# Reordered opening of the expert step sequence in the MoE layer: how the big-expert and small-expert streams are interleaved

A Trainium2 kernel in Tile, reviewed for correctness before it was run.

## The reference

~~~python
import jax, jax.numpy as jnp
from jax import lax
import numpy as np
D_MODEL = 1024
BATCH = 1
SEQ = 256
DEPTH = 2
RWKV_HEADS = 8
RWKV_HEAD_DIM = 64
RWKV_WIDTH = RWKV_HEADS * RWKV_HEAD_DIM
DECAY_LORA = 64
AAA_LORA = 64
GATE_LORA = 128
RWKV_GN_EPS = 64e-5
RWKV_COLS = 3 * RWKV_WIDTH + DECAY_LORA + AAA_LORA + GATE_LORA
CONF_WIDTH = 256
CONF_CONV_WIDTH = 31
CONF_COLS = 2 * CONF_WIDTH
SHORT_WIDTH = 256
SHORT_CONV_WIDTH = 3
SHORT_COLS = 3 * SHORT_WIDTH
N_BRANCHES = 3
GATE_COLS = N_BRANCHES * D_MODEL
IN_COLS = RWKV_COLS + CONF_COLS + SHORT_COLS + GATE_COLS
D_FF = 2816
N_EXPERTS = 8
TOP_K = 2
EXPERT_FF = 2816
MOE_BLOCK = 256
LN_EPS = 1e-5
kernel_name = "hybrid_rwkv7_conformer_shortconv_moe_deepnorm"
def _layernorm(x, g, b, eps=LN_EPS):
    xf = x.astype(jnp.float32)
    mu = jnp.mean(xf, axis=-1, keepdims=True)
    var = jnp.mean(jnp.square(xf - mu), axis=-1, keepdims=True)
    return ((xf - mu) * lax.rsqrt(var + eps) * g + b).astype(x.dtype)
def _causal_depthwise_conv(x, w):
    width, ch = w.shape
    return lax.conv_general_dilated(
        x, w[:, None, :].astype(x.dtype), window_strides=(1,), padding=[(width - 1, 0)],
        dimension_numbers=("NWC", "WIO", "NWC"), feature_group_count=ch)
def _rwkv7_scan(r, decay, k, v, kk, a):
    bn, _, h, n = r.shape
    def step(state, inp):
        r_t, w_t, k_t, v_t, kk_t, a_t = inp
        sa = jnp.einsum("bhvk,bhk->bhv", state, -kk_t)
        state = (state * w_t[:, :, None, :]
                 + sa[..., None] * (kk_t * a_t)[:, :, None, :]
                 + v_t[..., None] * k_t[:, :, None, :])
        out = jnp.einsum("bhvk,bhk->bhv", state, r_t)
        return state, out
    xs = tuple(jnp.moveaxis(t, 1, 0) for t in (r, decay, k, v, kk, a))
    s0 = jnp.zeros((bn, h, n, n), jnp.float32)
    _, out = lax.scan(step, s0, xs)
    return jnp.moveaxis(out, 0, 1)
def _rwkv7_branch(p, mu, w0, w2, a0, a2, g2, k_k, k_a, r_k, ln_g, ln_b, w_o):
    bn, s, _ = p.shape
    H, N, W = RWKV_HEADS, RWKV_HEAD_DIM, RWKV_WIDTH
    f32 = jnp.float32
    p_prev = jnp.pad(p, ((0, 0), (1, 0), (0, 0)))[:, :-1]
    p = p + (p_prev - p) * mu
    cuts = [W, 2 * W, 3 * W, 3 * W + DECAY_LORA, 3 * W + DECAY_LORA + AAA_LORA]
    r, k, v, pw, pa, pg = jnp.split(p, cuts, axis=-1)
    w = -jax.nn.softplus(-(w0 + jnp.tanh(pw) @ w2).astype(f32)) - 0.5
    decay = jnp.exp(-jnp.exp(w))
    a = jax.nn.sigmoid((a0 + pa @ a2).astype(f32))
    g = jax.nn.sigmoid(pg) @ g2
    heads = lambda t: t.reshape(bn, s, H, N)
    k = k.astype(f32)
    kk = heads(k * k_k)
    kk = kk / jnp.maximum(jnp.sqrt(jnp.sum(kk * kk, axis=-1, keepdims=True)), 1e-12)
    k = k * (1.0 + (a - 1.0) * k_a)
    r4, k4, v4 = heads(r.astype(f32)), heads(k), heads(v.astype(f32))
    o = _rwkv7_scan(r4, heads(decay), k4, v4, kk, heads(a))
    mean = jnp.mean(o, axis=-1, keepdims=True)
    var = jnp.mean(jnp.square(o - mean), axis=-1, keepdims=True)
    o = (o - mean) * lax.rsqrt(var + RWKV_GN_EPS) * ln_g.reshape(H, N) + ln_b.reshape(H, N)
    o = o + jnp.sum(r4 * k4 * r_k, axis=-1, keepdims=True) * v4
    o = (o.reshape(bn, s, W) * g).astype(p.dtype)
    return o @ w_o
def _conformer_conv_branch(p, dw, dw_b, ln_g, ln_b, w_o):
    u = p[..., :CONF_WIDTH] * jax.nn.sigmoid(p[..., CONF_WIDTH:])
    u = _causal_depthwise_conv(u, dw) + dw_b
    u = jax.nn.silu(_layernorm(u, ln_g, ln_b))
    return u @ w_o
def _short_conv_branch(p, dw, w_o):
    gb, gc, h = jnp.split(p, 3, axis=-1)
    return (gb * _causal_depthwise_conv(gc * h, dw)) @ w_o
def _hybrid_mixer(x, w_in, rwkv_mu, rwkv_w0, rwkv_w2, rwkv_a0, rwkv_a2, rwkv_g2, rwkv_k_k,
                  rwkv_k_a, rwkv_r_k, rwkv_ln_g, rwkv_ln_b, rwkv_w_o, conf_dw, conf_dw_b,
                  conf_ln_g, conf_ln_b, conf_w_o, short_dw, short_w_o, w_out):
    p = x @ w_in
    c1 = RWKV_COLS
    c2 = c1 + CONF_COLS
    c3 = c2 + SHORT_COLS
    p_rwkv, p_conf, p_short, p_gate = jnp.split(p, [c1, c2, c3], axis=-1)
    y_a = _rwkv7_branch(p_rwkv, rwkv_mu, rwkv_w0, rwkv_w2, rwkv_a0, rwkv_a2, rwkv_g2,
                        rwkv_k_k, rwkv_k_a, rwkv_r_k, rwkv_ln_g, rwkv_ln_b, rwkv_w_o)
    y_b = _conformer_conv_branch(p_conf, conf_dw, conf_dw_b, conf_ln_g, conf_ln_b, conf_w_o)
    y_c = _short_conv_branch(p_short, short_dw, short_w_o)
    g_a, g_b, g_c = jnp.split(jax.nn.sigmoid(p_gate), N_BRANCHES, axis=-1)
    return (g_a * y_a.astype(x.dtype) + g_b * y_b + g_c * y_c) @ w_out
def _swiglu(x, w_gate, w_up, w_down):
    return (jax.nn.silu(x @ w_gate) * (x @ w_up)) @ w_down
def _moe_swiglu(x, w_router, w_gate, w_up, w_down):
    bn, s, d = x.shape
    xf = x.reshape(-1, d)
    n_tok = xf.shape[0]
    logits = (xf @ w_router).astype(jnp.float32)
    top_logit, top_idx = lax.top_k(logits, TOP_K)
    top_w = jax.nn.softmax(top_logit, axis=-1)
    n_assign = n_tok * TOP_K
    expert = top_idx.reshape(-1).astype(jnp.int32)
    token = jnp.repeat(jnp.arange(n_tok, dtype=jnp.int32), TOP_K)
    weight = top_w.reshape(-1)
    order = jnp.argsort(expert)
    s_expert, s_token, s_weight = expert[order], token[order], weight[order]
    counts = jnp.bincount(expert, length=N_EXPERTS).astype(jnp.int32)
    starts = jnp.cumsum(counts) - counts
    padded = ((counts + MOE_BLOCK - 1) // MOE_BLOCK) * MOE_BLOCK
    pad_ends = jnp.cumsum(padded)
    pad_starts = pad_ends - padded
    rank = jnp.arange(n_assign, dtype=jnp.int32) - starts[s_expert]
    dest = pad_starts[s_expert] + rank
    n_rows = (-(-n_assign // MOE_BLOCK) + N_EXPERTS) * MOE_BLOCK
    n_blocks = n_rows // MOE_BLOCK
    row_token = jnp.zeros((n_rows,), jnp.int32).at[dest].set(s_token)
    row_weight = jnp.zeros((n_rows,), jnp.float32).at[dest].set(s_weight)
    block_start = jnp.arange(n_blocks, dtype=jnp.int32) * MOE_BLOCK
    block_expert = jnp.minimum(jnp.searchsorted(pad_ends, block_start, side="right"),
                               N_EXPERTS - 1)
    xb = xf[row_token].reshape(n_blocks, MOE_BLOCK, d)
    def expert_block(args):
        xs, e = args
        return (jax.nn.silu(xs @ w_gate[e]) * (xs @ w_up[e])) @ w_down[e]
    yb = lax.map(expert_block, (xb, block_expert))
    y_rows = yb.reshape(n_rows, d) * row_weight[:, None].astype(x.dtype)
    out = jnp.zeros_like(xf).at[row_token].add(y_rows)
    return out.reshape(bn, s, d)
def setup_inputs(seed: int = 0) -> dict:
    key = jax.random.key(seed)
    ks = jax.random.split(key, 40)
    L = DEPTH
    n_dense = (DEPTH + 1) // 2
    n_moe = DEPTH // 2
    beta = (8.0 * DEPTH) ** -0.25
    D, W = D_MODEL, RWKV_WIDTH
    def nrm(k, shape, scale):
        return jax.random.normal(k, shape, jnp.float32) * scale
    w0_base = -6.0 + 5.0 * (jnp.arange(W, dtype=jnp.float32) / (W - 1)) ** 0.9
    return {
        "x": nrm(ks[0], (BATCH, SEQ, D), 1.0),
        "w_in": nrm(ks[1], (L, D, IN_COLS), D ** -0.5),
        "rwkv_mu": jax.random.uniform(ks[2], (L, RWKV_COLS), jnp.float32),
        "rwkv_w0": w0_base + nrm(ks[3], (L, W), 0.1),
        "rwkv_w2": nrm(ks[4], (L, DECAY_LORA, W), 0.1 * DECAY_LORA ** -0.5),
        "rwkv_a0": nrm(ks[5], (L, W), 0.1),
        "rwkv_a2": nrm(ks[6], (L, AAA_LORA, W), AAA_LORA ** -0.5),
        "rwkv_g2": nrm(ks[7], (L, GATE_LORA, W), GATE_LORA ** -0.5),
        "rwkv_k_k": 0.85 + nrm(ks[8], (L, W), 0.02),
        "rwkv_k_a": 1.0 + nrm(ks[9], (L, W), 0.02),
        "rwkv_r_k": nrm(ks[10], (L, RWKV_HEADS, RWKV_HEAD_DIM), 0.1),
        "rwkv_ln_g": 1.0 + nrm(ks[11], (L, W), 0.02),
        "rwkv_ln_b": nrm(ks[12], (L, W), 0.02),
        "rwkv_w_o": nrm(ks[13], (L, W, D), W ** -0.5),
        "conf_dw": nrm(ks[14], (L, CONF_CONV_WIDTH, CONF_WIDTH), CONF_CONV_WIDTH ** -0.5),
        "conf_dw_b": nrm(ks[15], (L, CONF_WIDTH), 0.02),
        "conf_ln_g": 1.0 + nrm(ks[16], (L, CONF_WIDTH), 0.02),
        "conf_ln_b": nrm(ks[17], (L, CONF_WIDTH), 0.02),
        "conf_w_o": nrm(ks[18], (L, CONF_WIDTH, D), CONF_WIDTH ** -0.5),
        "short_dw": nrm(ks[19], (L, SHORT_CONV_WIDTH, SHORT_WIDTH), SHORT_CONV_WIDTH ** -0.5),
        "short_w_o": nrm(ks[20], (L, SHORT_WIDTH, D), SHORT_WIDTH ** -0.5),
        "w_out": nrm(ks[21], (L, D, D), beta * D ** -0.5),
        "ln1_g": 1.0 + nrm(ks[22], (L, D), 0.02),
        "ln1_b": nrm(ks[23], (L, D), 0.02),
        "ffn_w_gate": nrm(ks[24], (n_dense, D, D_FF), D ** -0.5),
        "ffn_w_up": nrm(ks[25], (n_dense, D, D_FF), D ** -0.5),
        "ffn_w_down": nrm(ks[26], (n_dense, D_FF, D), beta * D_FF ** -0.5),
        "moe_router": nrm(ks[27], (n_moe, D, N_EXPERTS), D ** -0.5),
        "moe_w_gate": nrm(ks[28], (n_moe, N_EXPERTS, D, EXPERT_FF), D ** -0.5),
        "moe_w_up": nrm(ks[29], (n_moe, N_EXPERTS, D, EXPERT_FF), D ** -0.5),
        "moe_w_down": nrm(ks[30], (n_moe, N_EXPERTS, EXPERT_FF, D), beta * EXPERT_FF ** -0.5),
        "ln2_g": 1.0 + nrm(ks[31], (L, D), 0.02),
        "ln2_b": nrm(ks[32], (L, D), 0.02),
    }
def reference(x, w_in, rwkv_mu, rwkv_w0, rwkv_w2, rwkv_a0, rwkv_a2, rwkv_g2, rwkv_k_k,
              rwkv_k_a, rwkv_r_k, rwkv_ln_g, rwkv_ln_b, rwkv_w_o, conf_dw, conf_dw_b,
              conf_ln_g, conf_ln_b, conf_w_o, short_dw, short_w_o, w_out, ln1_g, ln1_b,
              ffn_w_gate, ffn_w_up, ffn_w_down, moe_router, moe_w_gate, moe_w_up,
              moe_w_down, ln2_g, ln2_b):
    alpha = (2.0 * DEPTH) ** 0.25
    for i in range(DEPTH):
        mix = _hybrid_mixer(x, w_in[i], rwkv_mu[i], rwkv_w0[i], rwkv_w2[i], rwkv_a0[i],
                            rwkv_a2[i], rwkv_g2[i], rwkv_k_k[i], rwkv_k_a[i], rwkv_r_k[i],
                            rwkv_ln_g[i], rwkv_ln_b[i], rwkv_w_o[i], conf_dw[i], conf_dw_b[i],
                            conf_ln_g[i], conf_ln_b[i], conf_w_o[i], short_dw[i],
                            short_w_o[i], w_out[i])
        x = _layernorm(alpha * x + mix, ln1_g[i], ln1_b[i])
        j = i // 2
        if i % 2 == 0:
            f = _swiglu(x, ffn_w_gate[j], ffn_w_up[j], ffn_w_down[j])
        else:
            f = _moe_swiglu(x, moe_router[j], moe_w_gate[j], moe_w_up[j], moe_w_down[j])
        x = _layernorm(alpha * x + f, ln2_g[i], ln2_b[i])
    return x
_drawn_inputs = setup_inputs
def setup_inputs(seed=0):
    import zlib
    import numpy as np
    out = dict(_drawn_inputs(seed))
    spreads = {}
    factors = {'rwkv_w2': 8.0,
     'rwkv_a0': 3.947,
     'rwkv_k_k': 29.528,
     'rwkv_k_a': 8.0,
     'rwkv_ln_g': 20.63,
     'rwkv_ln_b': 28.254,
     'conf_dw_b': 4.157,
     'conf_ln_g': 21.591,
     'conf_ln_b': 15.684}
    for name, (base, spread) in spreads.items():
        noise = np.random.default_rng([zlib.crc32(name.encode()), seed]).standard_normal(out[name].shape)
        drawn = base * np.exp(spread * noise) if base else spread * noise
        out[name] = __import__('jax').numpy.asarray(drawn.astype(out[name].dtype))
    for name, factor in factors.items():
        out[name] = (out[name] * factor).astype(out[name].dtype)
    return out
~~~

## The kernel before

This version read memory that it had not written, or went out of bounds:

~~~text
RuntimeError: Attempt to read data for sbuf tensor xes_7906 (id: 841) accessed memory that's potentially conflicting with
  - Pi_7128 (line 342, 
~~~

Parts that the change does not touch are left out, as marked.

~~~python
import math
from contextlib import ExitStack
import numpy as np
import concourse.bass as bass
import concourse.bacc as bacc
import concourse.tile as tile
from concourse import mybir
from concourse.bass_utils import run_bass_kernel_spmd
F32 = mybir.dt.float32
F32R = mybir.dt.float32r
U32 = mybir.dt.uint32
I32 = mybir.dt.int32
AF = mybir.ActivationFunctionType
OP = mybir.AluOpType
AX = mybir.AxisListType
PSUM = bass.MemoryType.PSUM
D = 1024
T = 256
DEPTH = 2
NH = 8
CH = 4
FF = 2816
NE = 8
NJ = FF // 256
ALPHA = (2.0 * DEPTH) ** 0.25
LN_EPS = 1e-5
GN_EPS = 64e-5
EDEC = math.exp(-0.5)
R0, K0, V0, WA, PG, CF, SH, GT0 = 0, 4, 8, 12, 13, 14, 18, 24
PROJ_A = [(WA, PG), (K0, K0 + 1), (K0 + 2, K0 + 3), (R0, R0 + 1), (R0 + 2, R0 + 3),
          (V0, V0 + 1), (V0 + 2, V0 + 3)]
PROJ_B = [(CF, CF + 2), (CF + 1, CF + 3)]
PROJ_C = [(SH + 2, SH + 4), (SH + 3, SH + 5), (SH, SH + 1)]
PROJ_G = [(GT0 + 8 + n, GT0 + 16 + n) for n in range(8)]
PROJ_GA = [(GT0 + 2 * n, GT0 + 2 * n + 1) for n in range(4)]
RING, HL = 3, 3
CUT = (360,)
R2 = (2, 6), (3, 6)
STEPS = 1, 1, 1, 15
BIG = 4
LIMITS = 128, 64
LAG = 2
SPLITS = 3, 4, 3, 2, 3
PAR = {}
# ... lines 45 to 49 left out
NPAR = _n
# ... lines 51 to 119 left out
class Net:
    A_TAGS = ("a", "Pi", "QR", "XV", "r", "k", "kk", "v", "RH")
    def __init__(self, ctx, tc, A, out, dbg=None, stop=None):
# ... lines 123 to 126 left out
        self.cst = ctx.enter_context(tc.tile_pool(name="cst", bufs=1))
        self.act = ctx.enter_context(tc.tile_pool(name="act", bufs=1))
        self.ring = ctx.enter_context(tc.tile_pool(name="ring", bufs=RING))
        self.hl = ctx.enter_context(tc.tile_pool(name="hl", bufs=HL))
        self.psA = ctx.enter_context(tc.tile_pool(name="psA", bufs=3, space=PSUM))
        self.psB = ctx.enter_context(tc.tile_pool(name="psB", bufs=5, space=PSUM))
# ... lines 133 to 140 left out
    def pa(self):
        return self.psA.tile([128, 512], F32, name="pa")
    def pb(self):
        return self.psB.tile([128, 512], F32, name="pb")
    def fetch(self, src=None):
# ... lines 146 to 149 left out
        raw = pool.tile([128, 2048], F32, name=name)
# ... lines 151 to 165 left out
    def split(self, src):
        pool = self.pick(self.hls, self.nhl)
        self.nhl += 1
        with ExitStack() as es:
# ... lines 170 to 172 left out
            hi = pool.tile([128, 1024], F32R, name="hi")
            self.nc.scalar.copy(hi, src)
            lo = pool.tile([128, 1024], F32R, name="lo")
# ... lines 176 to 194 left out
    def hilo(self, pool, src, shape, name, bufs=None):
        hi = pool.tile(shape, F32R, name=name + "h", bufs=bufs)
        lo = pool.tile(shape, F32R, name=name + "l", bufs=bufs)
# ... lines 198 to 200 left out
    def constants(self):
        with self.tc.tile_pool(name="tmpc", bufs=1, side="right") as tp:
            self.constants_(tp)
    def constants_(self, tp):
        nc, cst, A = self.nc, self.cst, self.A
        jp = tp.tile([128, 128], I32, name="jp")
        nc.gpsimd.iota(jp, pattern=[[1, 128]], base=0, channel_multiplier=-1)
        self.ident = cst.tile([128, 128], F32, name="ident")
        nc.vector.tensor_scalar(self.ident, jp, 0.0, None, op0=OP.is_equal)
        self.upper = cst.tile([128, 128], F32, name="upper")
        nc.vector.tensor_scalar(self.upper, jp, 0.0, None, op0=OP.is_ge)
        ti = tp.tile([128, 128], I32, name="ti")
        nc.gpsimd.iota(ti, pattern=[[0, 2], [1, 64]], base=0, channel_multiplier=0)
        si = tp.tile([128, 1], I32, name="si")
        nc.gpsimd.iota(si, pattern=[[0, 1]], base=0, channel_multiplier=1)
        tf = tp.tile([128, 128], F32, name="tf")
        nc.vector.tensor_copy(tf, ti)
        pf = tp.tile([128, 1], F32, name="pf")
        nc.vector.tensor_copy(pf, si)
        half = tp.tile([128, 1], F32, name="half")
        nc.vector.tensor_scalar(half, pf, 64.0, None, op0=OP.is_ge)
        sf = tp.tile([128, 1], F32, name="sf")
        self.stt(sf, half, -64.0, pf)
        mask = self.mc.tile([128, 128], F32, name="mask")
# ... lines 225 to 227 left out
        sb = tp.tile([128, 1], F32, name="sb")
        ci = tp.tile([128, 1], I32, name="ci")
# ... lines 230 to 232 left out
        tb = tp.tile([128, 64], F32, name="tb")
        tbi = tp.tile([128, 64], I32, name="tbi")
        nc.gpsimd.iota(tbi, pattern=[[1, 4], [0, 16]], base=0, channel_multiplier=0)
        nc.vector.tensor_copy(tb, tbi)
        m1 = self.mc.tile([128, 64], F32, name="m1")
        m2 = self.mc.tile([128, 64], F32, name="m2")
        s2 = tp.tile([128, 1], F32, name="s2")
        t2 = tp.tile([128, 64], F32, name="t2")
# ... lines 241 to 246 left out
        self.od = self.mc.tile([128, 1], F32, name="od")
        nc.vector.tensor_single_scalar(ci, si, 1, op=OP.bitwise_and)
        nc.vector.tensor_copy(self.od, ci)
        self.ev = self.mc.tile([128, 1], F32, name="ev")
        nc.vector.tensor_scalar(self.ev, self.od, -1.0, 1.0, op0=OP.mult, op1=OP.add)
        self.nev = self.mc.tile([128, 1], F32, name="nev")
        nc.vector.tensor_scalar(self.nev, self.ev, -1.0, None, op0=OP.mult)
        eyei = tp.tile([128, 256], I32, name="eyei")
        nc.gpsimd.iota(eyei, pattern=[[1, 16], [-1, 16]], base=0, channel_multiplier=0)
        self.eye = self.mc.tile([128, 16, 16], F32, name="eye")
        nc.vector.tensor_scalar(self.eye.rearrange("p a b -> p (a b)"), eyei, 0.0, None, op0=OP.is_equal)
        self.bd = self.mc.tile([128, 128], F32, name="bd")
# ... lines 259 to 261 left out
        self.bdm = self.mc.tile([128, 128], F32, name="bdm")
        nc.vector.tensor_scalar(self.bdm, self.bd, 1.0 / 64.0, None, op0=OP.mult)
        self.hs = self.mc.tile([128, 4, 8], F32, name="hs")
# ... lines 265 to 268 left out
        self.hsm = self.mc.tile([128, 4, 8], F32, name="hsm")
        nc.vector.tensor_scalar(self.hsm, self.hs, 1.0 / 64.0, None, op0=OP.mult)
        pt = self.pb()
        self.hsT = self.mc.tile([8, 4, 128], F32, name="hsT")
# ... lines 273 to 275 left out
        self.onc = self.mc.tile([128, 128], F32, name="onc")
        nc.vector.memset(self.onc, 1.0 / 256.0)
        self.rst = self.mc.tile([128, 256], F32, name="rst")
        nc.vector.memset(self.rst, 1.0)
        nc.vector.memset(self.rst.rearrange("p (c t) -> p c t", t=64)[:, :, 0:1], 0.0)
        self.Sbd = [self.mc.tile([128, 4, 2, 64], F32, name=f"Sbd{i}") for i in range(2)]
        for t in self.Sbd:
            nc.vector.memset(t, 0.0)
        self.eps = cst.tile([128, 2], F32, name="eps")
        nc.vector.memset(self.eps[:, 0:1], LN_EPS)
        nc.vector.memset(self.eps[:, 1:2], GN_EPS)
    def params(self):
        nc = self.nc
        self.par = self.mc.tile([128, DEPTH, NPAR], F32, name="par")
        nc.gpsimd.dma_start(self.par, self.A["par"])
        self.omu = self.mc.tile([128, DEPTH, 18], F32, name="omu")
# ... lines 292 to 297 left out
    def start(self):
        nc, A = self.nc, self.A
        raw = self.ring.tile([128, 2048], F32, name="raw")
        w = A["wst"][0]
        self.unit = 1
        with self.tc.tile_pool(name="xin", bufs=1) as xp:
            xf = xp.tile([128, 8, T], F32, name="xf")
# ... lines 305 to 309 left out
            self.xTh = self.act.tile([128, 8, T], F32R, name="xTh")
            self.xTl = self.act.tile([128, 8, T], F32R, name="xTl")
# ... lines 312 to 333 left out
    def mixer(self, l):
# ... lines 335 to 339 left out
        W, WA_ = self.rwb, self.rw
        def t4(name, dt=F32, bufs=None):
            return (WA_ if name in self.A_TAGS else W).tile([128, 4, T], dt, name=name, bufs=bufs)
        dst = {"r": t4("r"), "k": t4("k"), "v": t4("v")}
        wa = W.tile([128, T], F32, name="Ls")
        pg = W.tile([128, T], F32, name="Tm")
        def shifted(ps, ct):
            t = W.tile([128, T], F32, name="sh", bufs=2)
# ... lines 348 to 352 left out
        P = W.tile([128, 16, 65], F32, name="P")
# ... lines 354 to 388 left out
        for pair in PROJ_A:
            ps = self.proj2()
            if pair[0] == WA:
                lora = self.ring.tile([128, 2048], F32, name="raw")[:, 0:1024]
# ... lines 393 to 413 left out
        d2 = W.tile([8, T], F32, name="d2")
        nc.vector.tensor_scalar(d2, ps[0:8, 0:T], 1e-24, None, op0=OP.max)
        nc.vector.reciprocal(d2, d2)
        QR = WA_.tile([128, 4, CH, 2, 64], F32, name="QR")
        BK = [W.tile([128, 4, 2, 64], F32, name="BK", bufs=5) for _ in range(CH)]
        c4 = "p a (c t) -> p a c t"
        Pv = P.rearrange("p (a c) t -> p a c t", c=CH)
        for i in range(4):
            t = W.tile([128, T], F32, name="sh", bufs=2)
# ... lines 423 to 442 left out
        PC = W.tile([128, 4, CH], F32, name="PC")
# ... lines 444 to 447 left out
        XV = WA_.tile([128, CH, NH, 64], F32, name="XV")
# ... lines 449 to 465 left out
        M = W.tile([128, 2, 2, NH, 128], F32, name="M")
# ... lines 467 to 476 left out
        for c in range(CH):
# ... lines 478 to 480 left out
            BKt.append(W.tile([128, NH, 64], F32, name="BK", bufs=5))
# ... lines 482 to 484 left out
        y = WA_.tile([128, 16, 32], F32, name="kk")
# ... lines 486 to 490 left out
        Ls = W.tile([128, 16, 16], F32, name="Ls")
        self.stt(Ls, y[:, :, 0:16], self.nev, y[:, :, 16:32], OP.mult, OP.subtract)
        Tm = W.tile([128, 16, 16], F32, name="Tm")
        nc.vector.tensor_copy(Tm, self.eye)
        tmp = W.tile([128, 256], F32, name="tmpT")
# ... lines 496 to 500 left out
        TT = WA_.tile([128, 16, 64], F32, name="r")
        TN = WA_.tile([128, 16, 64], F32, name="k")
        nc.gpsimd.memset(TT, 0.0)
        nc.gpsimd.memset(TN, 0.0)
        for dstT, view in ((TT, "p t s -> p t s"), (TN, "p t s -> p s t")):
            E = WA_.tile([128, 16, 2, 16], F32, name="RH")
# ... lines 507 to 514 left out
        LT = []
        for n, m in (("a", self.m1), ("Pi", self.m2)):
            Lt = WA_.tile([128, 16, 64], F32, name=n)
# ... lines 518 to 536 left out
        U = W.tile([128, 16, 64], F32, name="tmp", bufs=2)
# ... lines 538 to 548 left out
        U = W.tile([128, 16, 64], F32, name="tmp", bufs=2)
# ... lines 550 to 558 left out
        O = t4("P")
        S = None
        for c in range(CH):
# ... lines 562 to 573 left out
            RH = WA_.tile([128, NH, 64], F32, name="RH")
# ... lines 575 to 610 left out
            S = Sn
# ... lines 612 to 625 left out
        rs = W.tile([8, T], F32, name="d2")
# ... lines 627 to 646 left out
    def x_old(self, l):
        self.xo = []
        for m, n in enumerate(("r", "k")):
            t = self.rw.tile([128, D], F32, name=n)
            self.nc.gpsimd.dma_start(t, (self.A["xtok"] if l == 0 else self.xsave)[m])
            self.xo.append(t)
    def fill(self, l):
        nc, tc = self.nc, self.tc
        self.ybc = self.act.tile([128, 8, T], F32, name="ybc")
        yc = self.act.tile([128, 8, T], F32, name="ga")
        with tc.tile_pool(name="fl", bufs=1) as W:
            u = W.tile([128, 2, T + 30], F32, name="u")
            nc.gpsimd.memset(u[:, :, 0:30], 0.0)
            for i, pair in enumerate(PROJ_B):
                ps = yield from self.proj2_steps()
                sg = W.tile([128, T], F32, name="sg", bufs=2)
                nc.scalar.activation(sg, ps[:, T:2 * T], AF.Sigmoid)
                nc.vector.tensor_mul(u[:, i, 30:], ps[:, 0:T], sg)
            z = W.tile([128, 2, T + 2], F32, name="z")
            nc.gpsimd.memset(z[:, :, 0:2], 0.0)
            sy = W.tile([128, 2, T], F32, name="sy")
            for i, pair in enumerate(PROJ_C):
                ps = yield from self.proj2_steps()
                if i < 2:
                    sg = W.tile([128, T], F32, name="sg", bufs=2)
# ... lines 672 to 683 left out
            cv = W.tile([128, 2, T], F32, name="cv")
# ... lines 685 to 693 left out
            sq = W.tile([128, 2, T], F32, name="sy")
# ... lines 695 to 700 left out
            rs = W.tile([128, T], F32, name="sg", bufs=2)
# ... lines 702 to 724 left out
        self.ga = self.act.tile([128, 8, T], F32, name="ga")
# ... lines 726 to 728 left out
    def merge(self, l):
        nc = self.nc
        mh = self.rw.tile([128, 8, T], F32R, name="QR")
        ml = self.rw.tile([128, 8, T], F32R, name="XV")
        for g in range(2):
            raw = self.fetch()
            for hn in range(2):
# ... lines 736 to 744 left out
                t = self.rw.tile([128, 2, T], F32, name="RH")
# ... lines 746 to 762 left out
    def ln_rows(self, idx, pool, names=("lnG", "lnB")):
        G = pool.tile([128, D], F32, name=names[0])
        B = pool.tile([128, D], F32, name=names[1])
# ... lines 766 to 771 left out
    def norm(self, m, src, G, B, out=None):
# ... lines 773 to 775 left out
        st = cst.tile([128, 2, 6], F32, name="st", bufs=2)
# ... lines 777 to 781 left out
        mv = cst.tile([128, 2], F32, name="mv", bufs=2)
        nc.vector.bn_aggr(mv, st)
        rs = cst.tile([128, 1], F32, name="rs", bufs=2)
# ... lines 785 to 793 left out
    def to_T(self, m, dst=None):
        nc = self.nc
        if dst is None:
            if m == 0:
                self.xTh = self.act.tile([128, 8, T], F32R, name="xTh")
                self.xTl = self.act.tile([128, 8, T], F32R, name="xTl")
# ... lines 800 to 815 left out
    def ffn(self, l, W):
# ... lines 817 to 821 left out
                self.out_mm(hh[:, f, s], hl2[:, f, s], wd[f], m, 2 * j + f, 2 * NJ - 1, ns)
        todo = []
        for j in range(NJ):
            hh = W.tile([128, 2, T], F32R, name="hh", bufs=3)
            hl2 = W.tile([128, 2, T], F32R, name="hl2", bufs=3)
            for f in range(2):
                ps = self.proj2()
                sg = W.tile([128, T], F32, name="fs", bufs=2)
                nc.scalar.activation(sg, ps[:, 0:T], AF.Silu)
                nc.vector.tensor_mul(sg, sg, ps[:, T:2 * T])
                nc.scalar.copy(hh[:, f], sg)
                nc.vector.tensor_sub(hl2[:, f], sg, hh[:, f])
            todo.append((j, hh, hl2, list(self.halves())))
            if self.acc is None:
                self.acc = [self.pb() for _ in range(4)]
            if 1 <= j < NJ - 1:
                for m in range(2):
                    down(m, *todo[0])
                todo.pop(0)
        for t in todo:
            down(0, *t)
        for n in range(2):
            for t in todo:
                down(1, *t, (n,))
    def route_consts(self):
        nc, C = self.nc, self.cst
        self.rt = C.tile([128, 8, NE], F32, name="rt")
        nc.gpsimd.dma_start(self.rt, self.A["router"])
        it = C.tile([128, 128], I32, name="it")
        nc.gpsimd.iota(it, pattern=[[1, 128]], base=0, channel_multiplier=0)
        self.io8 = C.tile([128, NE], F32, name="io8")
        nc.vector.tensor_copy(self.io8, it[:, 0:NE])
        self.slot = C.tile([128, 128], F32, name="slot")
        nc.vector.tensor_scalar(self.slot, it, 1.0, None, op0=OP.add)
        self.ones = C.tile([128, 128], F32, name="ones")
        nc.vector.memset(self.ones, 1.0)
        self.identr = C.tile([128, 128], F32R, name="identr")
        nc.vector.tensor_copy(self.identr, self.ident)
        self.slot2 = C.tile([128, 128], F32, name="slot2")
        nc.vector.tensor_copy(self.slot2[:, 0:64], self.slot[:, 0:64])
        nc.vector.tensor_copy(self.slot2[:, 64:128], self.slot[:, 0:64])
        self.fold = C.tile([128, 64], F32, name="fold")
        nc.vector.tensor_add(self.fold, self.ident[:, 0:64], self.ident[:, 64:128])
        self.tie = C.tile([128, NE], F32, name="tie")
        nc.vector.tensor_scalar(self.tie, self.io8, -1.0, float(NE - 1), op0=OP.mult, op1=OP.add)
        nc.vector.memset(self.tie[:, 0:1], 8192.0)
        self.posr = C.tile([128, 2, NE], F32, name="posr")
        self.wtr = C.tile([128, 2, NE], F32, name="wtr")
        self.sel = C.tile([128, 2, NE], F32, name="sel")
        self.pos = C.tile([128, 2, NE], F32, name="pos")
        self.wt = C.tile([128, 2, NE], F32, name="wt")
        self.top = C.tile([128, 2, 8], F32, name="top")
        self.oh8 = C.tile([128, 2, 2, NE], F32, name="oh8")
        self.lg = C.tile([128, 2, NE], F32, name="lg")
        self.xkh = self.xkl = None
    def route_mm(self, m, xT):
        ps = self.psr = self.pa()
        for k in range(8):
            ins = self.nc.tensor.matmul(ps[:, 0:NE], lhsT=xT[:, k], rhs=self.rt[:, k], start=k == 0, stop=k == 7)
        return ins
    def route(self, m):
        nc, C, ps = self.nc, self.cst, self.psr
        nc.vector.tensor_copy(self.lg[:, m], ps[:, 0:NE])
        nc.vector.max(self.top[:, m], self.lg[:, m])
        idx = C.tile([128, 8], U32, name="idx", bufs=2)
        nc.vector.max_index(idx, self.top[:, m], self.lg[:, m])
        xf = C.tile([128, 2], F32, name="idxf", bufs=2)
        nc.vector.tensor_copy(xf, idx[:, 0:2])
        for j in range(2):
            nc.vector.tensor_scalar(self.oh8[:, m, j], self.io8, xf[:, j:j + 1], None, op0=OP.is_equal)
        nc.vector.tensor_add(self.sel[:, m], self.oh8[:, m, 0], self.oh8[:, m, 1])
    def places(self):
        nc = self.nc
        for m in range(2):
            ps = self.pa()
            if m:
                nc.tensor.matmul(ps[:, 0:NE], lhsT=self.ones, rhs=self.sel[:, 0], start=True, stop=False)
            nc.tensor.matmul(ps[:, 0:NE], lhsT=self.upper, rhs=self.sel[:, m], start=m == 0, stop=True)
            nc.vector.tensor_mul(self.pos[:, m], ps[:, 0:NE], self.sel[:, m])
    def weights(self, W):
        nc, C = self.nc, self.cst
        ps = self.pb()
        for m in range(2):
            nc.tensor.matmul(ps[:, 0:NE], lhsT=self.ones, rhs=self.sel[:, m], start=m == 0, stop=m == 1)
        cnt = C.tile([128, NE], F32, name="cnt")
        nc.vector.tensor_copy(cnt, ps[:, 0:NE])
        self.rank(cnt, W)
        ex = C.tile([128, 2, 2], F32, name="ex")
        for m in range(2):
            nc.vector.tensor_scalar(ex[:, m], self.top[:, m, 0:2], self.top[:, m, 0:1], None, op0=OP.subtract)
        nc.scalar.activation(ex, ex, AF.Exp)
        den = C.tile([128, 2], F32, name="den")
        nc.vector.tensor_add(den, ex[:, :, 0], ex[:, :, 1])
        nc.vector.reciprocal(den, den)
        for m in range(2):
            nc.vector.tensor_scalar(ex[:, m], ex[:, m], den[:, m:m + 1], None, op0=OP.mult)
            nc.vector.tensor_scalar(self.wt[:, m], self.oh8[:, m, 0], ex[:, m, 0:1], None, op0=OP.mult)
            self.stt(self.wt[:, m], self.oh8[:, m, 1], ex[:, m, 1:2], self.wt[:, m])
        self.permute(self.wtr, self.wt, W)
        self.dump("pos", self.pos)
        self.dump("wt", self.wt)
    def rank(self, cnt, W):
        nc, C = self.nc, self.cst
        tmp = W.tile([128, 256], F32, name="fs", bufs=2)
        key = C.tile([128, NE], F32, name="key")
        self.stt(key, cnt, float(NE), self.tie)
        sq = tmp[:, 0:64].rearrange("p (a b) -> p a b", a=NE)
        nc.vector.tensor_tensor(sq, key[:, None, :].to_broadcast([128, NE, NE]),
                                key[:, :, None].to_broadcast([128, NE, NE]), op=OP.is_gt)
        rk = C.tile([128, NE], F32, name="rk")
        nc.vector.tensor_reduce(rk, sq, axis=AX.X, op=OP.add)
        self.perm = C.tile([128, NE, NE], F32, name="perm")
        nc.vector.tensor_tensor(self.perm, rk[:, None, :].to_broadcast([128, NE, NE]),
                                self.io8[:, :, None].to_broadcast([128, NE, NE]), op=OP.is_equal)
        nc.vector.tensor_mul(sq, self.perm, self.io8[:, None, :].to_broadcast([128, NE, NE]))
        of = C.tile([128, NE], F32, name="of")
        nc.vector.tensor_reduce(of, sq, axis=AX.X, op=OP.add)
        self.order = C.tile([128, NE], I32, name="order")
        nc.vector.tensor_copy(self.order, of)
        self.permute(self.posr, self.pos, W)
        self.cap = C.tile([128, NE], F32, name="cap")
        nc.vector.tensor_scalar(self.cap, rk, float(BIG), float(LIMITS[0] - LIMITS[1]), op0=OP.is_lt, op1=OP.mult)
        nc.vector.tensor_scalar(self.cap, self.cap, float(LIMITS[1]), None, op0=OP.add)
        over = C.tile([128, NE], F32, name="over")
        nc.vector.tensor_sub(over, cnt, self.cap)
        most = C.tile([128, 1], F32, name="most")
        nc.vector.tensor_reduce(most, over, axis=AX.X, op=OP.max)
        nc.vector.tensor_scalar(most, most, 0.0, None, op0=OP.max)
        self.most = C.tile([128, 1], I32, name="mosti")
        nc.vector.tensor_copy(self.most, most)
    def permute(self, out, src, W):
        nc = self.nc
        t = W.tile([128, 256], F32, name="fs", bufs=2)[:, 0:128].rearrange("p (m a b) -> p m a b", m=2, a=NE)
        for m in range(2):
            nc.vector.tensor_mul(t[:, m], self.perm, src[:, m, None, :].to_broadcast([128, NE, NE]))
        nc.vector.tensor_reduce(out, t, axis=AX.X, op=OP.add)
    def one_hots(self, big, small, W):
        nc = self.nc
        oh = W.tile([128, 2, 256], F32R, name="ohm", bufs=2)
        ins = []
        for m in range(2):
            if big is not None:
                pos = self.posr if big else self.pos
                ins.append(nc.vector.tensor_scalar(oh[:, m, 0:128], self.slot, pos[:, m, big:big + 1], None,
                                                   op0=OP.is_equal))
            if small is not None:
                ins.append(nc.vector.tensor_scalar(oh[:, m, 128:256], self.slot2, self.posr[:, m, small:small + 1],
                                                   None, op0=OP.is_equal))
        return oh, ins
    def gather(self, oh, big, small, W):
        nc = self.nc
        a, b = (0 if big else 128), (192 if small else 128)
        w = b - a
        xb = W.tile([128, 2, 8, 128], F32R, name="xeb", bufs=2) if big else None
        xs = W.tile([128, 8, 128], F32R, name="xes", bufs=2) if small else None
        def mms(k, pool):
            ps = pool()
            s = slice(k * 128, (k + 1) * 128)
            for p, x in enumerate((self.xkh, self.xkl)):
                for m in range(2):
                    nc.tensor.matmul(ps[:, p * w:(p + 1) * w], lhsT=x[:, m, s], rhs=oh[:, m, a:b],
                                     start=m == 0, stop=m == 1)
            return ps[:, 0:2 * w].rearrange("p (h c) -> p h c", h=2)
        def copies(pv, k):
            if small:
                nc.scalar.copy(xs[:, k].rearrange("p (h c) -> p h c", h=2), pv[:, :, w - 64:w])
            if big:
                return nc.scalar.copy(xb[:, :, k], pv[:, :, 0:128])
        return xb, xs, mms, copies
    def expert_unit(self, r, j, c):
        if r == 0:
            return self.A["wst"][self.base + 3 * j + c]
        if not self.who:
            for i in range(1, NE):
                self.who[i] = self.nc.values_load(self.order[0:1, i:i + 1], engines=(mybir.EngineType.SP,),
                                                  min_val=0, max_val=NE - 1)
        src = self.A["wst"][bass.ds(self.who[r] * (3 * NJ) + (self.base + 3 * j + c), 1)]
        return src.rearrange("a p c -> p (a c)")
    def moe(self, W):
        nc, tc = self.nc, self.tc
        acc = self.macc
        u, n = self.unit, sum(n for _, n in self.rings)
        order = [(self.pick(self.rings, u + i), "raw") for i in range(n)] + [(self.act, "ga")]
        self.cycle = [order[(i - u) % (n + 1)] for i in range(n + 1)]
        self.base, self.who = u, {}
        E = mybir.EngineType
        streams = [[(r, j) for r in range(BIG) for j in range(NJ)],
                   [(r, j) for r in range(BIG, NE) for j in range(NJ)]]
        steps = [streams[0].pop(0) for _ in range(2)]
        while streams[0] or streams[1]:
            for st in (streams[1], streams[0]):
                if st:
                    steps.append(st.pop(0))
        halves = []
        for i in range(len(steps) + LAG):
            if i < len(steps):
                halves += [(0, steps[i], h) for h in range(4)]
            if i >= LAG:
                halves += [(1, steps[i - LAG], f) for f in range(2)]
        later, now, seq = [], 0, 0
        def at(lag, fn):
            nonlocal seq
            seq += 1
            left = len(halves) - now
            lag = min(lag, 1 if left < 10 else 2 if left < 18 else lag)
            later.append((now + lag, seq, fn))
        def due(t):
            while True:
                ready = sorted(x for x in later if x[0] <= t)
                if not ready:
                    return
                later.remove(ready[0])
                ready[0][2]()
        xe, oht, Y, hid, gps, ohs = {}, {}, {}, {}, {}, {}
        def turn(r, lag):
            oh, c = ohs[r]
            def mm():
                ps = self.psB.tile([128, 512], F32R, name="pb")
                for m in range(2):
                    nc.tensor.transpose(ps[:, m * 128:(m + 1) * 128], oh[:, m, c:c + 128], self.identr)
                def cp():
                    oht[r] = W.tile([128, T], F32R, name="oht", bufs=4)
                    nc.scalar.copy(oht[r], ps[:, 0:T])
                at(4, cp)
            at(lag, mm)
        def coming(big, small, lag, gap):
            def go():
                oh, _ = self.one_hots(big, small, W)
                xb, xs, mms, copies = self.gather(oh, big is not None, small is not None, W)
                if big is not None:
                    xe[big], ohs[big] = xb, (oh, 0)
                if small is not None:
                    xe[small], ohs[small] = xs, (oh, 128)
                for k in range(8):
                    def pe(k=k):
                        pv = mms(k, self.pb)
                        at(min(gap, 3), lambda: copies(pv, k))
                    at(1 + gap * k, pe)
                for i, r in enumerate((big, small)):
                    if r is not None:
                        turn(r, 8 * gap + 4 + 4 * i)
            at(lag, go)
        def hidden_big(r, j, ps):
            sg = W.tile([128, 256], F32, name="fs", bufs=2)
            nc.scalar.activation(sg, ps[:, 0:256], AF.Silu)
            nc.vector.tensor_mul(sg, sg, ps[:, 256:512])
            def turned():
                pt = self.pa()
                for f in range(2):
                    nc.tensor.transpose(pt[:, f * 128:(f + 1) * 128], sg[:, f * 128:(f + 1) * 128], self.ident)
                pv = pt[:, 0:256].rearrange("p (a t) -> p a t", a=2)
                def split():
                    hh = W.tile([128, 2, 128], F32R, name="hh", bufs=2)
                    hl = W.tile([128, 2, 128], F32R, name="hl2", bufs=2)
                    nc.scalar.copy(hh, pv)
                    nc.vector.tensor_sub(hl, pv, hh)
                    hid[r, j] = hh, hl
                at(3, split)
            at(1, turned)
        def hidden_small(r, j, ps):
            gu = W.tile([128, 512], F32, name="gu")
            nc.scalar.copy(gu, ps)
            pt = self.pa()
            for f in range(4):
                nc.tensor.matmul(pt[:, f * 64:(f + 1) * 64], lhsT=gu[:, f * 128:(f + 1) * 128], rhs=self.fold,
                                 start=True, stop=True)
            pv = pt[:, 0:256].rearrange("p (a t) -> p a t", a=4)
            def act():
                sg = W.tile([128, 2, 64], F32, name="fs", bufs=2)
                nc.scalar.activation(sg, pv[:, 0:2], AF.Silu)
                nc.vector.tensor_mul(sg, sg, pv[:, 2:4])
                def split():
                    hh = W.tile([128, 2, 128], F32R, name="hh", bufs=2)
                    nc.scalar.copy(hh[:, :, 0:64], sg)
                    nc.vector.tensor_sub(hh[:, :, 64:128], sg, hh[:, :, 0:64])
                    hid[r, j] = (hh,)
                at(2, split)
            at(3, act)
        def scatter(r, quick=False):
            y = Y.pop(r)
            d = 0 if quick else 1
            def half(n):
                s = slice(n * 512, (n + 1) * 512)
                yh = W.tile([128, 512], F32R, name="yh", bufs=2)
                yl = W.tile([128, 512], F32R, name="yl", bufs=2)
                nc.scalar.copy(yh, y[n])
                nc.vector.tensor_sub(yl, y[n], yh)
                def mm(m):
                    ps = self.pb()
                    nc.tensor.matmul(ps, lhsT=oht[r][:, m * 128:(m + 1) * 128], rhs=yh, start=True, stop=False)
                    nc.tensor.matmul(ps, lhsT=oht[r][:, m * 128:(m + 1) * 128], rhs=yl, start=False, stop=True)
                    at(3 * d, lambda: self.stt(acc[:, m, s], ps, self.wtr[:, m, r:r + 1], acc[:, m, s]))
                for m in range(2):
                    at(d * (1 + 4 * m + 6 * n), lambda m=m: mm(m))
            at(4 * d, lambda: half(0))
            at(6 * d, lambda: half(1))
        def product(kind, rj, i, hl):
            r, j = rj
            big = r < BIG
            hi, lo = hl
            if kind == 0:
                if i == 0:
                    gps[rj] = self.pa()
                ps = gps[rj]
                for kk in range(2):
                    k, s = 2 * i + kk, slice(kk * 512, (kk + 1) * 512)
                    if big:
                        self.mm3(ps, xe[r][:, 0, k], xe[r][:, 1, k], hi[:, s], lo[:, s], k == 0, k == 7)
                    else:
                        self.mm2(ps, xe[r][:, k], hi[:, s], lo[:, s], k == 0, k == 7)
                if i == 3:
                    del gps[rj]
                    at(4, lambda: (hidden_big if big else hidden_small)(r, j, ps))
            else:
                while rj not in hid:
                    x = min(later)
                    later.remove(x)
                    x[2]()
                if r not in Y:
                    Y[r] = [self.pb(), self.pb()]
                for n in range(2):
                    s = slice(n * 512, (n + 1) * 512)
                    first, last = j == 0 and i == 0, j == NJ - 1 and i == 1
                    h = hid[rj]
                    if big:
                        self.mm3(Y[r][n], h[0][:, i], h[1][:, i], hi[:, s], lo[:, s], first, last)
                    else:
                        self.mm2(Y[r][n], h[0][:, i], hi[:, s], lo[:, s], first, last)
                if i == 1:
                    del hid[rj]
                    if j == NJ - 1:
                        scatter(r, quick=now > len(halves) - 8)
        oh, _ = self.one_hots(0, None, W)
        xe[0], _, mms, copies = self.gather(oh, True, False, W)
        ohs[0] = oh, 0
        for k in range(8):
            ins = copies(mms(k, self.pa), k)
            if k == 5:
                self.after(SPLITS[1], ins)
        with tc.manual_schedule(engines={E.PE, E.DVE, E.Activation, E.SP}):
            raw = None
            for now, (kind, rj, i) in enumerate(halves):
                if i % 2 == 0:
                    raw = self.fetch(self.expert_unit(*rj, 2 if kind else i // 2))
                h = i % 2
                hl = self.split(raw[:, h * 1024:(h + 1) * 1024])
                product(kind, rj, i, hl)
                if now == 0:
                    at(1, lambda: self.weights(W))
                    for m in range(2):
                        at(3, lambda m=m: nc.scalar.mul(acc[:, m], self.xt[m], ALPHA))
                    coming(None, BIG, 2, 1)
                    turn(0, 18)
                r, j = rj
                if kind == 0 and i == 0 and j == 3 and 0 < r + 1 < BIG:
                    coming(r + 1, r + 1 + BIG, 1, 4)
                due(now)
            due(1 << 30)
    def mm2(self, out, l, rh, rl, start, stop):
        self.nc.tensor.matmul(out, lhsT=l, rhs=rh, start=start, stop=False)
        self.nc.tensor.matmul(out, lhsT=l, rhs=rl, start=False, stop=stop)
    def spill(self, W, base, after):
        nc, tc, K = self.nc, self.tc, self.cst
        most = nc.values_load(self.most[0:1, 0:1], min_val=0, max_val=T)
        wst = self.A["wst"]
        pos = K.tile([128, 2, NE], F32, name="spos")
        wt = K.tile([128, 2, NE], F32, name="swt")
        tmp = K.tile([128, 2, NE - 1], F32, name="rot")
        oh = W.tile([128, 2, 128], F32R, name="ohm", bufs=2)
        both = self.ring.tile([128, 2048], F32, name="raw")
        xe = both[:, 0:1024].rearrange("p (k t) -> p k t", k=8)
        ya = both[:, 1024:2048]
        oht = W.tile([128, T], F32, name="oht", bufs=4)
        raw = [W.tile([128, 512], F32, name=n, bufs=2) for n in ("yh", "yl", "yh", "yl")]
        sg = W.tile([128, 256], F32, name="fs", bufs=2)
        h = W.tile([128, 2, 128], F32, name="hh", bufs=2)
        ps, pt = self.pa(), self.pb()
        pr = self.psA.tile([128, 512], F32R, name="pa")
# ... lines 1200 to 1241 left out
    def run(self):
        nc, tc = self.nc, self.tc
        self.mixc = ExitStack()
        self.mc = self.mixc.enter_context(tc.tile_pool(name="mixc", bufs=1))
        self.start()
        dram = self.ctx.enter_context(tc.tile_pool(name="dram", bufs=1, space=bass.MemoryType.DRAM))
        self.xsave = dram.tile([2, 128, D], F32, name="xsave")
        for l in range(DEPTH):
            moe = l % 2
            rw = ExitStack()
            self.rw = W = rw.enter_context(tc.tile_pool(name=f"rw{l}", bufs=1, side="right", reuse_waits="tile"))
            with tc.tile_pool(name=f"rwb{l}", bufs=1, reuse_waits="tile") as self.rwb:
# ... lines 1254 to 1257 left out
            with tc.tile_pool(name=f"ring{l}", bufs=RING2, reuse_waits="tile") as R, \
                    tc.tile_pool(name=f"hl{l}", bufs=HL2, reuse_waits="tile") as H:
# ... lines 1260 to 1264 left out
                G, B = self.ln_rows(2 * l, W, ("kk", "v"))
                x = self.act.tile([128, 2, D], F32, name="ga")
                self.xt = [x[:, m] for m in range(2)]
                if moe:
                    self.macc = self.act.tile([128, 2, D], F32, name="ybc")
                    kh, kl = [self.act.tile([128, 2, D], F32R, name=n) for n in ("xTh", "xTl")]
                xT = []
                for m in range(2):
                    ins = self.norm(m, [self.acc[2 * m], self.acc[2 * m + 1]], G, B)
                    if moe:
                        xT.append(W.tile([128, 8, 128], F32, name=("a", "r")[m]))
# ... lines 1276 to 1297 left out
                with tc.tile_pool(name=f"ffn{l}", bufs=1, side="right", reuse_waits="tile") as W:
                    if not moe:
                        G, B = self.ln_rows(2 * l + 1, W)
# ... lines 1301 to 1306 left out
                    else:
# ... lines 1308 to 1310 left out
                        gb = self.ring.tile([128, 2, D], F32, name="raw")
# ... lines 1312 to 1314 left out
                        fin = self.ring.tile([128, 2, D], F32, name="raw")
# ... lines 1316 to 1323 left out
                    self.dump(f"x2{l}0", self.xt[0])
                self.rings.pop()
                self.hls.pop()
def kernel(**inputs):
    arrays = pack(inputs)
    nc = bacc.Bacc("TRN2", target_bir_lowering=False, num_devices=1)
    A, feed = {}, {}
    for k, v in arrays.items():
        feed[f"in_{k}"] = v
        A[k] = nc.dram_tensor(f"in_{k}", v.shape, mybir.dt.from_np(v.dtype), kind="ExternalInput").ap()
    out = nc.dram_tensor("out_0_dram", (2, 128, D), F32, kind="ExternalOutput").ap()
# ... lines 1335 to 1340 left out
~~~

## The change

The MoE loop interleaves a stream of big-expert steps with a stream of small-expert steps. The change opens with three steps of expert 0 instead of two, so the first small expert's gathered activations are complete before any product reads them. Two groups of two small steps and one big step then let the small stream catch up, after which the streams alternate as before. No work is added or removed; only the order of the steps changes.

~~~diff
--- before.py
+++ after.py
@@ -1006,9 +1006,11 @@
         self.base, self.who = u, {}
         E = mybir.EngineType
         streams = [[(r, j) for r in range(BIG) for j in range(NJ)],
                    [(r, j) for r in range(BIG, NE) for j in range(NJ)]]
-        steps = [streams[0].pop(0) for _ in range(2)]
+        steps = [streams[0].pop(0) for _ in range(3)]
+        for i in range(2):
+            steps += [streams[1].pop(0), streams[1].pop(0), streams[0].pop(0)]
         while streams[0] or streams[1]:
             for st in (streams[1], streams[0]):
                 if st:
                     steps.append(st.pop(0))
~~~

## The check

The check is the build for the chip, then a run in the instruction-level simulator with its race detector on. The run must end, and the outputs must be finite and agree with the reference within bounds. The ways it can end:

A. it passes
B. a data race: two accesses to the same memory (SBUF, PSUM or DRAM) that nothing orders, a PSUM bank conflict among them
C. a semaphore race: a wait that different increments can meet, or an increment or clear that is not ordered with a wait and can change what the wait sees
D. deadlock or hang: instructions wait on each other for ever, whether the build finds the cycle, the simulator stops, or the run times out
E. NaN or inf turns up in an output or on the way
F. wrong values: finite, but they differ from the reference by more than the check allows
G. a read of memory that was never written or still holds another tile's data, or an access out of bounds
H. the build refuses the kernel: no space, an operand or instruction that the hardware rules do not allow, or a check of the builder such as low-precision accumulation
I. the chip stops the program with an error

## The review, before the run

**Timeline.** Write Bm and Sm for the m-th big and small step. The new order is B0 B1 B2 S0 S1 B3 S2 S3 B4 S4 B5 S5 and so on. From m = 5, Bm is step 2m; from m = 4, Sm is step 2m+1. Step i ≥ 2 starts at half 6i−4, and up to step 85 its two down halves fall at 6i+12 and 6i+13. All 88 steps and 528 halves are still emitted.

**Earlier fault.** `coming(None, BIG, 2, 1)` runs `go` at half 2, the gather matmuls at 3..10 and the copies at 4..11. The old order read k = 6, 7 at half 11, before that half's `due(now)` emitted the k = 7 copy. S0 now starts at half 14, so every slice of `xes` is written first.

**Checked and found safe.**
- Later gathers: `coming(1, 5, 1, 4)` is called at half 26 and its copies end at 59. B11 starts at 128 and S11 at 134.
- `xeb` and `xes`, two slots each: the third tiles are written after B14, behind the last reads in B10 and S10.
- `ohm`: both early turns run at 18 and the next `one_hots` at 27.
- `oht`, four slots: the tiles of experts 2 and 6 come after half 200, long after the scatters of 0 and 4.
- `hh` and `hl2`: a split lands at offset 11 or 12 in its step and its last read is at 17. The next split follows that read.
- `psA`: at most three tiles are live.
- `psB`: at half 67 `turn(5)` precedes the copy that frees `turn(1)`'s bank. At half 150 a scatter matmul also wants a sixth bank. The freeing instructions are on ACT and DVE and need no later PE work, so neither closes a cycle.
- Dynamic weight loads: `order` is computed by `weights` at half 1 and first read by SP at half 14.
- Numerics: each expert keeps its accumulation order; only the interleaving of experts changes.

**Place of least trust: `yh` and `yl` in `scatter`, `bufs=2`.** The old order put B10 at step 19 and S10 at step 22, so the two scatters began 18 halves apart. The new order puts them at steps 20 and 21, only six apart.

`scatter(0)` is called at half 133 and `scatter(4)` at 139. Halves run from `at(4 * d, lambda: half(0))` and `at(6 * d, lambda: half(1))`; matmuls follow at `d * (1 + 4 * m + 6 * n)`:

- expert 0, n = 0: written at 137, last matmul at 142
- expert 0, n = 1: written at 139, last matmul at 150
- expert 4, n = 0: written at 143, last matmul at 148
- expert 4, n = 1: to be written at 145

At 143 the third tile takes the slot freed at 142. At 145 both slots are held by tiles whose final PE reads are emitted at 148 and 150. The first write of the fourth tile, `nc.scalar.copy(yh, y[n])`, must therefore wait for the PE to reach half 148.

The loop is under `manual_schedule` for PE, DVE, Activation and SP, so each keeps code order. Half 146 begins with `split`, whose `self.nc.scalar.copy(hi, src)` sits behind the blocked ACT copy. PE's products of half 146 read that `hi`, and PE's matmuls of half 148 come after them. ACT at 145 waits for PE at 148, PE at 148 is behind PE at 146, PE at 146 waits for ACT at 146, and that is behind ACT at 145. The cycle is closed, and `yl` is short of a slot in the same way.

The old spacing avoided this: expert 0's last `yh` read came 17 halves after its scatter began, and expert 4's first write came 22 after. The end-of-loop shortening in `at` does not apply, since almost 400 halves remain. The same collision would recur for experts 1/5 and 2/6.

The remaining doubt is whether the omitted lines in `split` let its copy pass an earlier ACT instruction. The visible code gives no sign of that. A slot cycle is found while the kernel is built.

Chances: A 9%, B 2%, C 1%, D 80%, E 1%, F 2%, G 3%, H 1%, I 1%.

Forecast: D.

## The result

The version deadlocked.

~~~text
DeadlockException: Deadlock detected!
Tile yh_9867 (needed by I-9869, InstTensorCopy from kernel.py::1109) is waiting for a slot of tag 'yh' (without tag= or offset=, a tile's tag is its name) of pool 'ffn1' (bufs=2); all of that tag's slots are held by yh_9769, yh_9833.
Tile raw_10065 (needed by I-10066, InstDMACopy from kernel.py::157) is waiting for a slot of tag 'raw' (without tag= or offset=, a tile's tag is its name) of pool 'ring1' (bufs=3); all of that tag's slots are held by raw_10039, raw_9872, raw_9901.
If the tiles on a line above must be live at the same time, raise bufs= for their tag or give some of them another tag.
  line 1337, in kernel: with tile.TileContext(nc) as tc:
~~~

## The repair

A later version passed the same check. Against the failing version:

~~~diff
--- before.py
+++ after.py
@@ -1029,18 +1029,19 @@
             later.append((now + lag, seq, fn))
         def due(t):
             while True:
                 ready = sorted(x for x in later if x[0] <= t)
                 if not ready:
                     return
                 later.remove(ready[0])
                 ready[0][2]()
         xe, oht, Y, hid, gps, ohs = {}, {}, {}, {}, {}, {}
+        self.spare = 0
         def turn(r, lag):
             oh, c = ohs[r]
             def mm():
                 ps = self.psB.tile([128, 512], F32R, name="pb")
                 for m in range(2):
                     nc.tensor.transpose(ps[:, m * 128:(m + 1) * 128], oh[:, m, c:c + 128], self.identr)
                 def cp():
                     oht[r] = W.tile([128, T], F32R, name="oht", bufs=4)
                     nc.scalar.copy(oht[r], ps[:, 0:T])
@@ -1095,34 +1096,38 @@
                 def split():
                     hh = W.tile([128, 2, 128], F32R, name="hh", bufs=2)
                     nc.scalar.copy(hh[:, :, 0:64], sg)
                     nc.vector.tensor_sub(hh[:, :, 64:128], sg, hh[:, :, 0:64])
                     hid[r, j] = (hh,)
                 at(2, split)
             at(3, act)
         def scatter(r, quick=False):
             y = Y.pop(r)
-            d = 0 if quick else 1
             def half(n):
                 s = slice(n * 512, (n + 1) * 512)
                 yh = W.tile([128, 512], F32R, name="yh", bufs=2)
                 yl = W.tile([128, 512], F32R, name="yl", bufs=2)
                 nc.scalar.copy(yh, y[n])
                 nc.vector.tensor_sub(yl, y[n], yh)
                 def mm(m):
                     ps = self.pb()
                     nc.tensor.matmul(ps, lhsT=oht[r][:, m * 128:(m + 1) * 128], rhs=yh, start=True, stop=False)
                     nc.tensor.matmul(ps, lhsT=oht[r][:, m * 128:(m + 1) * 128], rhs=yl, start=False, stop=True)
-                    at(3 * d, lambda: self.stt(acc[:, m, s], ps, self.wtr[:, m, r:r + 1], acc[:, m, s]))
+                    at(0 if quick else 2, lambda: self.stt(acc[:, m, s], ps, self.wtr[:, m, r:r + 1], acc[:, m, s]))
                 for m in range(2):
-                    at(d * (1 + 4 * m + 6 * n), lambda m=m: mm(m))
-            at(4 * d, lambda: half(0))
-            at(6 * d, lambda: half(1))
+                    if quick:
+                        mm(m)
+                    else:
+                        self.spare = max(self.spare, now + 1)
+                        at(self.spare - now, lambda m=m: mm(m))
+                        self.spare += 3
+            at(0 if quick else 4, lambda: half(0))
+            at(0 if quick else 9 if r >= BIG else 6, lambda: half(1))
         def product(kind, rj, i, hl):
             r, j = rj
             big = r < BIG
             hi, lo = hl
             if kind == 0:
                 if i == 0:
                     gps[rj] = self.pa()
                 ps = gps[rj]
                 for kk in range(2):
~~~

## Which parts matter

Each of these was run through the same check:

- only the part of the repair at lines 1038 to 1038 (from `def turn(r, lag):`) of the failing version: deadlocked, as before
- the repair without its part at lines 1104 to 1104 (from `d = 0 if quick else 1`) of the failing version: passed the check

## Why

**The fault.** The new opening moves expert 0's last step and expert 4's last step next to each other. `scatter` still holds its tiles as long as before, with `yh` and `yl` at `bufs=2`.

**Half numbers.** The new order puts expert 0's last step at step 20 and expert 4's at step 21. A step i from 2 to 85 has its second down half at 6i+13. So `scatter(0)` is called at half 133 and `scatter(4)` at half 139. The lags in `scatter` then give:

| tile | written | last matmul emitted |
|---|---|---|
| expert 0, n=0 | 137 | 142 |
| expert 0, n=1 | 139 | 150 |
| expert 4, n=0 | 143 | 148 |
| expert 4, n=1 | 145 | later |

The third tile takes the first tile's slot. The fourth finds both slots held.

**The cycle, in code order.**
- The holders, tiles two and three, are written at 139 and 143.
- The waiter, `nc.scalar.copy(yh, y[n])`, comes at the end of half 145.
- After it come the ACT copy `self.nc.scalar.copy(hi, src)` of half 146 and PE's products of 146 that read that `hi`.
- Only then come the matmuls at 148 and 150 that release the holders.

Inside `tc.manual_schedule` each listed engine keeps code order. The waiter waits for PE at 148. PE is stopped at 146, waiting for an ACT copy that stands behind the waiter.

**The tool's lines.** Line 1109, counted from the hunk header, is that `yh` copy. The message names two `yh` holders numbered below the waiter. No `yl` tile is listed. That agrees with `nc.vector.tensor_sub(yl, y[n], yh)`, which first needs the blocked `yh`. The `raw` line is a consequence. All three `raw` holders are numbered after `yh_9867`, so SP fetched ahead while the ACT copies that read them sat behind the blocked one.

**The repair.** The step order stays, and the later version passes, so the reordering also answers the earlier bad read of `xes`. In the repair:

- Outside the `quick` path and the shortened lags at the end of the loop, `self.spare` spaces the scatter matmuls at least three halves apart. Expert 0's fall at 138, 141, 144 and 147, so its second tile is free after 147 instead of 150.
- The lag `9 if r >= BIG else 6` moves expert 4's second half from 145 to 148. Its slot then depends on no later PE work.
- With the counter but a lag of 6, the copy at 145 would still wait for PE at 147, behind the products of 146.
- With `stt` two halves after its matmul and the next matmul three after, one scatter bank is live at a time. By count that fits the two accumulators of each of two experts into the five `psB` banks.

This is a cure: the same work runs in an order without a cycle.

**What the runs decide.** `self.spare = 0` alone deadlocked as before, since nothing read it. Leaving the line `d = 0 if quick else 1` in place still passed, so its deletion is only tidying. What decides lies in the changed lines of `half` and the two `at(...)` calls below it, with the counter's initial value as their support.

**Not settled.** Those lines were not run apart from each other. Whether the later start alone would do is not run. Raising `bufs=` to 3 for `yh` and `yl` would cover the three tiles live at 145. It is not run, and the free SBUF space is not shown.

## On a chip

The build stops on the cycle, so no program reaches a chip. If the same waits were loaded they could never be met, and the Trainium skill's page "Debugging Trainium Hangs" names an unsatisfiable set of dependencies or semaphore waits as a cause of hangs; the rest is from the code, and no chip run is shown.

## The review in hindsight

The forecast was right, and so was the cause. The deciding step was to turn the step order into half numbers: "The new order puts them at steps 20 and 21, only six apart". Setting write and last-read halves beside `bufs=2` then left the fourth tile without a slot at 145. Following ACT and PE from there closed the cycle, and the tool named the same copy and tag.

The bank check has a small gap. It looked at halves 67 and 150 and said "The freeing instructions are on ACT and DVE and need no later PE work". At 145 the `stt` that frees the bank of the matmul at 142 is queued after `half(1)`, so on DVE it stands behind the blocked `tensor_sub`. By count the matmul at 146 would then find five banks held: `Y[4][1]`, two of `Y[1]`, and those of the matmuls at 142 and 144. That is a second way into the same cycle, and it does not change the answer.

## What to carry to other kernels

When the order of interleaved streams changes, recount every delayed epilogue that shares tags between them, because an unchanged lag can overlap once the streams' ends move closer. For each tag, list the first write and last read of every tile in code order and compare the number live with `bufs`. Where engines keep code order, a write whose slot is freed only by a later instruction on another engine is safe only if that instruction needs nothing queued behind the write.
